# A change to a kernel

A Trainium2 kernel in raw Bass. Each change is traced through the code before it is run; then its result is given, and at the end why.

## The inputs

From the reference program:

~~~python
D_MODEL = 1024
BATCH = 1
SEQ = 256
DEPTH = 2
N_MIXERS = 2
MLA_HEADS = 8
MLA_Q_RANK = 384
MLA_KV_RANK = 256
MLA_NOPE_DIM = 128
MLA_ROPE_DIM = 64
MLA_V_DIM = 128
ROPE_THETA = 10000.0
MOBA_HEADS = 8
MOBA_HEAD_DIM = D_MODEL // MOBA_HEADS
MOBA_BLOCK = 256
MOBA_TOP_K = 3
REL_BUCKETS = 32
REL_MAX_DISTANCE = 1024
D_FF = 4 * D_MODEL
Q_BLOCK = 128
RMS_EPS = 1e-6
N_MLA_LAYERS = (DEPTH + 1) // 2
N_MOBA_LAYERS = DEPTH // 2
DEPTH_2 = 1
GRID_W = 64
CTX_LEN = 256
EPS = 1e-6
NA_HEADS = 8
HEAD_DIM = 64
NA_WIDTH = NA_HEADS * HEAD_DIM
NA_ROWS = 8
NA_COLS = 16
SSD_HEADS = 8
SSD_HEAD_DIM = 64
SSD_WIDTH = SSD_HEADS * SSD_HEAD_DIM
SSD_GROUPS = 2
SSD_STATE = 128
SSD_CONV = 3
SSD_CHUNK = 128
GN = SSD_GROUPS * SSD_STATE
XBC_WIDTH = SSD_WIDTH + 2 * GN
MIX_WIDTH = NA_WIDTH + SSD_WIDTH
IN_WIDTH = 3 * NA_WIDTH + SSD_WIDTH + XBC_WIDTH + 2 * SSD_HEADS
D_FF_2 = 2816
FFN_CONV = 3
_drawn_inputs = setup_inputs
def setup_inputs(seed=0):
    out = dict(first_inputs(seed))
    for name, value in second_inputs(seed + 1).items():
        if name != "x":
            out[name + "_2"] = value
    return out
def setup_inputs(seed=0):
    import zlib
    import numpy as np
    out = dict(_drawn_inputs(seed))
    spreads = {}
    factors = {'mla_q_a_norm': 5.154,
     'mla_kv_a_norm': 3.461,
     'mla_q_nope_norm': 5.835,
     'mla_q_rope_norm': 8.0,
     'mla_k_nope_norm': 7.248,
     'mla_k_rope_norm': 8.0,
     'moba_q_norm': 8.0,
     'moba_k_norm': 8.0,
     'ctx_2': 5.284,
     'ada_b_2': 4.563,
     'norm1_w_2': 3.671,
     'rpb_2': 8.0,
     'ssd_conv_b_2': 57.518,
     'a_log_2': 3.469,
     'ssd_d_2': 64.0,
     'ssd_norm_w_2': 5.502,
     'norm2_w_2': 3.37,
     'ffn_conv_b_2': 35.345}
    for name, (base, spread) in spreads.items():
        noise = np.random.default_rng([zlib.crc32(name.encode()), seed]).standard_normal(out[name].shape)
        drawn = base * np.exp(spread * noise) if base else spread * noise
        out[name] = __import__('jax').numpy.asarray(drawn.astype(out[name].dtype))
    for name, factor in factors.items():
        out[name] = (out[name] * factor).astype(out[name].dtype)
    return out
~~~

## The kernel

This version passes the check below. Parts that the changes do not touch are left out, as marked.

~~~python
import math
from contextlib import ExitStack
import numpy as np
import concourse.bass as bass
from concourse import mybir
F32 = mybir.dt.float32
F32R = mybir.dt.float32r
I32 = mybir.dt.int32
ALU = mybir.AluOpType
ACT = mybir.ActivationFunctionType
AX = mybir.AxisListType
P = 128
T = 256
D = 1024
KD = D // P
EPS = 1e-6
H = 8
QR, KVR, NOPE, ROPE, VD = 384, 256, 128, 64, 128
FF = 4096
BUCKETS = 32
# ... lines 21 to 24 left out
NEG = -1e30
SLOT = 2048
# ... lines 27 to 35 stand in the diff
        out[name] = at
        at += n
    out[None] = at
    return out
CA, RA, KA = starts(COLS), starts(ROWS), starts(CONSTS)
# ... lines 41 to 44 left out
def alternate(steps):
    seq = [(0, 0), (0, 1), (1, 0)]
    for s in range(1, steps):
# ... lines 48 to 54 stand in the diff
def plan():
    small, at = {}, 0
    for name, n in SMALL:
        small[name] = at
# ... lines 59 to 89 left out
MLPS = {"mlp0": "d0", "mlp1": "d1"}
GC, GU, RELEASED, SU = plan()
# ... lines 92 to 104 left out
def window_order():
# ... lines 106 to 114 left out
    for kind, i in seq:
        if kind != "O":
            units[(kind, i)] = n
            n += 1
    return seq, units
def spread(ap, at, n):
# ... lines 121 to 128 stand in the diff
        def sem(name):
            return stack.enter_context(nc.semaphore(name))
        raw = sbuf("raw", [P, 2, SLOT])
        split = sbuf("split", [P, 2, 2, SLOT], F32R)
        acts = sbuf("acts", [P, 2, 2, 2048], F32R)
        x = sbuf("x", [P, 2, D])
        work = sbuf("work", [P, 6144])
        bias = sbuf("bias", [P, 4096])
        gates = sbuf("gates", [P, 2, D])
        arena = sbuf("arena", [P, 14336])
        cols = sbuf("cols", [P, CA[None]])
        rows = sbuf("rows", [P, RA[None]])
        consts = sbuf("consts", [P, KA[None]])
# ... lines 142 to 148 stand in the diff
        sc = sbuf("sc", [P, 2, 8])
        ps = [stack.enter_context(nc.psum_tensor(f"bank{i}", [P, 512], F32)) for i in range(8)]
        def col(name, a=0, n=None):
            n = COLS[name] - a if n is None else n
            return cols[:, CA[name] + a:CA[name] + a + n]
        def row(name, a=0, n=None):
            n = ROWS[name] - a if n is None else n
            return rows[:, RA[name] + a:RA[name] + a + n]
        def const(name, a=0, n=None):
            n = CONSTS[name] - a if n is None else n
            return consts[:, KA[name] + a:KA[name] + a + n]
# ... lines 160 to 169 left out
        ident = const("ident")
        q0 = view(arena, 0, 2, H * 192)
        kv = view(arena, 3072, 2, H * 256)
        qnT = view(arena, 7168, H, T)
        knT = view(arena, 9216, H, T)
        qpT = view(arena, 11264, 4, T)
# ... lines 176 to 182 stand in the diff
        relu_t = view(arena, 0, 2, 512)
        square_t = view(arena, 1024, 2, 512)
        ctx = view(work, 0, 2, D)
        nqk = view(arena, 0, 2, 2 * NA)
# ... lines 187 to 201 left out
        select = arena[0:16, 0:2048]
# ... lines 203 to 206 left out
        gact = view(arena, 1024, 2, T)
        prod_t = view(arena, 2048, 2, T)
# ... lines 209 to 220 stand in the diff
        def act_pair(which, k, a, n):
            return tuple(acts[:, which, p, k * T + a:k * T + a + n] for p in range(2))
        x_in_sb = sem("x_loaded")
        ctx_in_sb = sem("ctx_loaded")
        params_in, consts_in_sb = sem("params_loaded"), sem("consts_loaded")
        select_in_sb = sem("select_loaded")
        rpb_loaded = sem("rpb_loaded")
        w_loaded = [sem(f"w_loaded{i}") for i in range(2)]
        hi_ready, lo_ready = sem("w_hi_ready"), sem("w_lo_ready")
        gemm_ready, down_used = sem("gemm_ready"), sem("chunk_used")
        out_hi, hidden_hi, glu_taps = sem("head_out_hi_ready"), sem("hidden_hi_ready"), sem("glu_outer_taps")
        down_loaded = [sem(f"glu_down_loaded{i}") for i in range(2)]
# ... lines 233 to 239 stand in the diff
        dve_step, pool_step = sem("dve_step"), sem("pool_step")
        normed = sem("rows_normed")
        x_normed = [sem(f"x_normed{t}") for t in range(2)]
        x_added, x_sq = sem("gated_product_added"), sem("x_squares_summed")
        latents_normed, heads_normed = sem("latents_normed"), sem("heads_normed")
        sq_ready, sq_used = sem("squares_ready"), sem("squares_used")
        angles, rotations = sem("angles_ready"), sem("rotations_ready")
        max_ready, exp_done, probs_ready = sem("max_ready"), sem("exp_done"), sem("probs_ready")
        silu_c, squared = sem("silu_c"), sem("relu_squared")
        ada_in = [sem(f"ada_in{i}") for i in range(2)]
        ada_used, ctx_terms = sem("ada_used"), sem("ctx_terms")
        means_ready, roots_ready = sem("means_ready"), sem("roots_ready")
        conv_mid, conv_act = sem("conv_centre"), sem("conv_activated")
        sp_abs, sp_exp, sp_u, sp_ln = (sem("softplus_" + n) for n in ("abs", "exp", "one_plus", "ln"))
        a_exp, dA_ready, ecum_ready = sem("a_exp"), sem("dA_ready"), sem("exp_cum")
        xw_ready, seg_exp = sem("xw_ready"), sem("seg_exp")
        w_mat, y_used, nqk_ready = sem("mask_matrix_ready"), sem("mask_matrix_used"), sem("nqk_rotated")
        glu_mid, glu_act = sem("glu_centre"), sem("glu_activated")
        out_ready, stored = sem("out_ready"), sem("stored")
        def gbank(u):
            return ps[u % 4]
        def sbank(u):
            return ps[4 + u % 4]
        def gemm_out(eng, u, i=None):
            eng.wait_ge(gemm_ready, u + 1 if i is None else 4 * i + (u + 1))
        def gemm_gone(eng, u):
            eng.wait_ge(gemm_free[u % 4], u // 4 + 1)
        def small_out(eng, u):
            eng.wait_ge(small_ready, u + 1)
        def small_gone(eng, u):
            eng.wait_ge(small_free[u % 4], u // 4 + 1)
# ... lines 271 to 273 left out
            def step(self, ins):
                ins.then_inc(self.sem, 1)
                self.n += 1
            def settle(self):
                self.eng.wait_ge(self.sem, self.n + self.turn)
# ... lines 279 to 285 left out
        def released(eng, c, i=None, per=0):
            kind, value = RELEASED[c]
# ... lines 288 to 301 left out
        def _(sp):
            sp.dma_start(x[:, :, :], x_in).then_inc(x_in_sb, 16)
            def load(name, j, i=None, pitch=0):
                c = GC[name] + j
                w, at = weights[name], j
# ... lines 307 to 348 left out
            def load_down(step, i=None):
                if i is not None or step >= 2:
                    sp.wait_ge(down_lo, step - 1 if i is None else 4 * i + (step - 1))
# ... lines 352 to 374 left out
        def _(pool):
            pool.memset(half[:, :], -0.5).then_inc(pool_step, 1)
            pool.wait_ge(pool_step, 1)
            def roots(first, last):
                for n in range(first, last):
# ... lines 380 to 402 stand in the diff
            roots(7, 9)
            for n in range(8):
# ... lines 405 to 407 left out
                pool.dma_start(bias[:, 2048 * u:2048 * u + 2048], weights["ada"][n + 2]).then_inc(ada_in[u], 16)
                acc, t = part[:, 12 + n // 2, :], [ctx_term(n, kk) for kk in range(4)]
                sums = [(t[0], t[0], t[1]), (t[2], t[2], t[3])] + ([(t[0], t[0], t[2]), (acc, acc, t[0])] if n % 2
                                                                   else [(acc, t[0], t[2])])
                for m, (dst, a, b) in enumerate(sums):
                    if m > 1:
                        pool.wait_ge(pool_step, CTX0 + 7 * (n // 2) + 3 * (n % 2) + m)
                    pool.tensor_tensor(dst, a, b, ALU.add).then_inc(pool_step, 1)
# ... lines 416 to 422 left out
        def _(pe):
            def small_start(u):
                if u >= 4:
                    pe.wait_ge(small_free[u % 4], u // 4)
            def gemm_start(u, i=None):
                if u >= 4:
                    pe.wait_ge(gemm_free[u % 4], u // 4 if i is None else i + u // 4)
            def weights_in(c, i=None, pitch=0):
                pe.wait_ge(lo_ready, c + 1 if i is None else pitch * i + (c + 1))
# ... lines 432 to 452 left out
            def rows_units(c, u, kts, width, piece, lhs, group=1, i=None, pitch=0):
                pieces = range(0, width, piece)
                for g in range(group):
                    weights_in(c + g, i, pitch)
                    w = slot(c + g, kts, width)
                    for m, a in enumerate(pieces):
                        for t in range(len(lhs)):
                            n = u + len(lhs) * m + t
                            if g == 0:
                                gemm_start(n, i)
                            for k in range(kts):
                                ins = product(gbank(n)[:, 0:piece], lhs[t](kts * g + k),
                                              tuple(p[:, k, a:a + piece] for p in w),
                                              g == 0 and k == 0, g == group - 1 and k == kts - 1)
                            if g == group - 1:
                                ins.then_inc(gemm_ready, 1)
                    if g < group - 1:
                        ins.then_inc(down_used, 1)
            def rows_gemm(name, chunks, kts, width, piece, lhs, group=1):
                per = len(lhs) * (width // piece)
                for j in range(0, chunks, group):
                    rows_units(GC[name] + j, GU[name] + per * (j // group), kts, width, piece, lhs, group)
            def rows_of(which, kts=0):
                return [lambda k, t=t: act_pair(which, kts + k, t * P, P) for t in range(2)]
# ... lines 477 to 484 left out
            def mlp(name, steps, tiles, turns, after=None):
                c0, u0, d0 = GC[name], GU[name], SU[MLPS[name]]
                seq = alternate(steps)
                def up(n, s, i=None):
                    weights_in(c0 + n, i, 8)
                    cols_unit(c0 + n, u0 + s, (0, 1), (0, 0), i)
                def down(n, s, i=None):
                    weights_in(c0 + n, i, 8)
                    pe.wait_ge(act_lo, LO0[name] + s + 1 if i is None else 4 * i + (LO0[name] + s + 1))
                    w = slot(c0 + n, tiles, D)
                    for half_ in range(2):
                        for t in range(2):
                            for k in range(tiles):
                                kt = (s % 2) * 2 + k
                                ins = product(sbank(d0 + 2 * half_ + t)[:, :], act_pair(1, kt, t * P, P),
                                              tuple(p[:, k, 512 * half_:512 * half_ + 512] for p in w),
                                              i is None and s == 0 and k == 0,
                                              i is None and s == steps - 1 and k == tiles - 1)
                            if i is None and s == steps - 1:
                                ins.then_inc(small_ready, 1)
                    if i is not None or s < steps - 1:
                        ins.then_inc(down_used, 1)
                for n in range(3):
                    if n == 2:
                        for u in range(d0, d0 + 4):
                            small_start(u)
                    (down if seq[n][0] else up)(n, seq[n][1])
                with pe.Fori(0, turns) as i:
                    for n in range(3, 11):
                        (down if seq[n][0] else up)(n, seq[n][1], i)
                for n in range(3 + 8 * turns, len(seq)):
# ... lines 516 to 521 stand in the diff
                    if kind == "S":
                        small_start(u)
                        scores(u, h)
                    elif kind == "P":
# ... lines 526 to 528 left out
                    else:
                        small_gone(pe, SU[name] + unit_c[("P", h)])
                        small_start(u)
                        pt = att[:, 2048 + 1024 * (h % 2):2048 + 1024 * (h % 2) + 384]
# ... lines 533 to 542 stand in the diff
                                    for a, f in enumerate(fs) for t in range(2)])
            for n in range(3):
                small_gone(pe, SU["cT"] + n)
            rows_gemm("mla_uq", 4, 3, 384, 384, rows_of(1))
# ... lines 547 to 561 left out
            def scores0(u, h):
# ... lines 563 to 567 left out
                pe.matmul(b[:, T:384], qpT[a:a + 64, h // 2, 0:P], kpT[a:a + 64, 0:P], start=False, stop=True)\
                    .then_inc(small_ready, 1)
# ... lines 570 to 794 left out
            d0 = SU["d2"]
# ... lines 796 to 798 left out
            def down(s, i=None):
                pe.wait_ge(act_lo, LO0["glu"] + s + 1 if i is None else 4 * i + (LO0["glu"] + s + 1))
                pe.wait_ge(down_lo, s + 1 if i is None else 4 * i + (s + 1))
                at = 2 * (s % 2)
                for half_ in range(2):
                    for t in range(2):
# ... lines 805 to 807 left out
                        if i is None and s == KF2 - 1:
                            ins.then_inc(small_ready, 1)
# ... lines 810 to 816 left out
            with pe.Fori(0, 5) as i:
                for s in range(1, 5):
                    up(s + 1, i)
                    down(s, i)
# ... lines 821 to 829 stand in the diff
                    return act.activation(out_, in_, ACT.Copy)
                return act.activation(out_, in_, ACT.Copy, scale=scale)
            def split_hi(c, i=None, pitch=0):
                loads = 16 * (c // 2 + 1)
                act.wait_ge(w_loaded[c % 2], loads if i is None else 8 * pitch * i + loads)
                n = chunk_width(c)
                copy(split[:, c % 2, 0, 0:n], raw[:, c % 2, 0:n]).then_inc(hi_ready, 1)
# ... lines 837 to 841 left out
            def empty(u, dst, n=512, scale=None, a=0):
                gemm_out(act, u)
                src = gbank(u)[:, a:a + n]
                copy(dst, src, scale).then_inc(gemm_free[u % 4], 1)
            def small_empty(u, dst, n=512, scale=None):
                small_out(act, u)
                copy(dst, sbank(u)[:, 0:n], scale).then_inc(small_free[u % 4], 1)
# ... lines 849 to 852 left out
            def pair_empty(u, dst, scale=None):
                small_out(act, u)
                copy(dst, halves(u), scale).then_inc(small_free[u % 4], 1)
# ... lines 856 to 871 left out
            def norm_second_tile(root):
                act.wait_ge(roots_ready, root)
                copy(xn[:, 1, :], x[:, 1, :], stat[:, 1:2]).then_inc(x_normed[1], 1)
# ... lines 875 to 880 left out
            def mlp(name, steps, turns, hidden, beside=None, peel=0):
                c0, seq = GC[name], alternate(steps)
                def chunk(n, i=None):
                    used(c0 + n, i, 8)
                    if not seq[n][0]:
                        hidden(seq[n][1], i)
                    if beside:
                        beside(n, i)
                for n in range(3 + 8 * peel):
                    chunk(n)
                with act.Fori(peel, turns) as i:
                    for n in range(3, 11):
# ... lines 893 to 912 stand in the diff
                    k = 2 * n + f
                    ins = copy(acts[:, 1, 0, k * T:(k + 1) * T], sbank(SU["cT"] + n)[:, f * T:(f + 1) * T],
# ... lines 915 to 920 stand in the diff
                    u, t, p = GU[name] + m, m % 2, m // 2
                    if m % per == 0 and (name, m) != ("mla_ukv", 4):
# ... lines 923 to 928 left out
                    sq = att[:, 512 * (n % 2):512 * (n % 2) + 2 * w].rearrange("p (a b) -> p a b", a=2)
                    act.activation(sq, src, ACT.Square).then_inc(sq_ready, 1)
# ... lines 931 to 936 stand in the diff
            for n in range(4):
                pair_empty(SU["kn"] + n, pair(knT, n), col("k_nope"))
            for n in range(2):
                pair_empty(SU["qp"] + n, pair(qpT, n))
            used(GC["mla_ukv"] + 1)
            def causal_attention(name, count):
                def probabilities(h):
                    b = h % 2
                    act.wait_ge(max_ready, count + h + 1)
                    for tile, a, n in ((1, 0, 256), (0, 256, 128)):
                        ins = act.activation(att[:, 1024 + 512 * b + a:1024 + 512 * b + a + n],
                                             att[:, 512 * b + a:512 * b + a + n], ACT.Exp,
                                             bias=stat[:, 56 + 2 * b + tile:57 + 2 * b + tile],
# ... lines 950 to 954 left out
                def head_out(h):
                    u = SU[name] + unit_c[("O", h)]
                    small_out(act, u)
                    copy(acts[:, 1, 0, h * T:(h + 1) * T], sbank(u)[:, 0:T]).then_inc(out_hi, 1)
                for h in range(H + 2):
                    if h < H:
                        probabilities(h)
                    if h >= 2:
# ... lines 963 to 983 stand in the diff
                    act.activation(relu_t[:, s % 2, :], gbank(u)[:, :], ACT.Relu).then_inc(gemm_free[u % 4], 1)
                    act.wait_ge(gemm_free[u % 4], u // 4 + 1 if i is None else i + (u // 4 + 1))
                    hi = acts[:, 1, 0, 512 * (s % 2):512 * (s % 2) + 512]
                    if name == "mlp0":
                        act.activation(hi, relu_t[:, s % 2, :], ACT.Square).then_inc(hidden_hi, 1)
                        return
                    act.activation(square_t[:, s % 2, :], relu_t[:, s % 2, :], ACT.Square).then_inc(squared, 1)
                    act.wait_ge(squared, s + 1 if i is None else 4 * i + (s + 1))
                    copy(hi, square_t[:, s % 2, :]).then_inc(hidden_hi, 1)
                mlp(name, 16, 3, hidden, beside, peel)
            project_to_x("mla_o")
# ... lines 995 to 1007 stand in the diff
                    used(c0 + j, i, 4)
# ... lines 1009 to 1058 left out
            for j in range(4):
# ... lines 1060 to 1062 left out
                for n in (2 * j, 2 * j + 1):
                    u, y, m = conv_units[n]
                    gemm_out(act, u)
                    act.activation(y, gbank(u)[:, 0:m], ACT.Identity, scale=col("conv_w", 3 * n + 1, 1),
                                   bias=col("conv_b", n, 1)).then_inc(conv_mid, 1)
# ... lines 1068 to 1103 left out
            for i in range(2 * H + 1):
                if i < 2 * H:
                    u = SU["na"] + unit_w[("S", i)]
                    act.wait_ge(max_ready, 2 * H + i + 1)
                    act.activation(att[:, 1024 + 512 * (i % 2):1536 + 512 * (i % 2)], sbank(u)[:, :], ACT.Exp,
                                   bias=stat[:, 56 + i % 2:57 + i % 2], accum_out=stat[:, 60 + i % 2:61 + i % 2])\
# ... lines 1110 to 1158 left out
        def _(v):
            st = Steps(v, dve_step)
            step, settle = st.step, st.settle
            roots = []
# ... lines 1163 to 1228 left out
            def scaled_lo(name, n, k0, tiles, gain, hi):
                u = SU[name] + n
                v.wait_ge(act_hi, hi)
                for a in range(tiles):
                    at = (k0 + a) * T
# ... lines 1234 to 1239 left out
            def add_units(units, ns, small=False, gate=None):
# ... lines 1241 to 1253 left out
                if gate is not None:
                    for n in ns:
                        half, t = n // 2, n % 2
                        dst = x[:, t, 512 * half:512 * (half + 1)]
                        v.tensor_tensor(dst, dst, att[:, 512 * n:512 * (n + 1)], ALU.add).then_inc(x_added, 1)
# ... lines 1259 to 1265 left out
            def mlp(name, steps, turns, per, hidden, beside=None, peel=0, after=None):
                c0, seq = GC[name], alternate(steps)
                def chunk(n, i=None):
                    used(c0 + n, i, 8)
                    if not seq[n][0]:
                        hidden(seq[n][1], i)
                    if beside:
                        beside(n, i)
                for n in range(3 + 8 * peel):
                    chunk(n)
                with v.Fori(peel, turns) as i:
                    st.enter(i, per, peel)
                    for n in range(3, 11):
                        chunk(n, i)
                st.leave(turns - peel)
                for n in range(3 + 8 * turns, len(seq) - 1):
# ... lines 1282 to 1295 stand in the diff
                step(v.tensor_scalar(ang[:, 32 * t:32 * t + 32], const("inv_freq"), posf[:, t:t + 1], None, ALU.mult))
            settle()
            step(v.tensor_scalar(turns, ang, 1.0 / (2 * math.pi), MAGIC, ALU.mult, ALU.add))
# ... lines 1299 to 1308 left out
            step(v.tensor_scalar(sines, ang, pi32, -pi32, ALU.min, ALU.max))
            settle()
            step(v.scalar_tensor_tensor(cosines, sines, -1.0, sines, ALU.mult, ALU.min))
# ... lines 1312 to 1317 stand in the diff
            for s_, (a, n) in enumerate(widths):
                for t in range(2):
# ... lines 1320 to 1332 left out
                step(v.scalar_tensor_tensor(kp[t], kp[t], stat[:, 6 + t:7 + t], row("k_rope"), ALU.mult, ALU.mult))
# ... lines 1334 to 1349 left out
            for n in range(16):
# ... lines 1351 to 1365 left out
                at = (8 if n < 8 else 40) + 8 * t + 2 * p
# ... lines 1367 to 1376 left out
            qp = qh[:, :, NOPE:192]
            step(v.tensor_tensor(qp, qp, spread(stat[:, 24:40], 1, ROPE), ALU.mult))
            settle()
            step(v.tensor_tensor(qp, qp, spread(row("q_rope"), 0, 16), ALU.mult))
# ... lines 1381 to 1397 left out
            def causal_attention(name, scale, bias_of, count):
# ... lines 1399 to 1418 left out
                def head_lo(h):
                    u = SU[name] + unit_c[("O", h)]
                    v.wait_ge(out_hi, count + h + 1)
                    v.tensor_tensor(acts[:, 1, 1, h * T:(h + 1) * T], sbank(u)[:, 0:T],
                                    acts[:, 1, 0, h * T:(h + 1) * T].bitcast(F32), ALU.subtract)\
                        .then_inc(small_free[u % 4], 1)
# ... lines 1425 to 1436 left out
            def square_relu(name):
                def hidden(s, i=None):
                    u, b = GU[name] + s, s % 2
                    if name == "mlp0":
                        v.wait_ge(gemm_free[u % 4], u // 4 + 1 if i is None else i + (u // 4 + 1))
                        step(v.tensor_tensor(square_t[:, b, :], relu_t[:, b, :], relu_t[:, b, :], ALU.mult))
                        settle()
                    v.wait_ge(hidden_hi, HID0[name] + s + 1 if i is None else 4 * i + (HID0[name] + s + 1))
                    v.tensor_tensor(acts[:, 1, 1, 512 * b:512 * b + 512], square_t[:, b, :],
# ... lines 1446 to 1481 stand in the diff
                    for m in range(j - 1, j + 1) if j % 2 else ():
                        v.wait_ge(sq_ready, 4 * i + (17 + m))
                        sq = att[:, 512 * (m % 2):512 * (m % 2) + 512].rearrange("p (a b) -> p a b", a=4)
                        v.tensor_reduce(stat[:, bass.ds(8 * i + (8 + 16 * (m % 2) + 4 * (m // 2)), 4)], sq, AX.X,
                                        ALU.add).then_inc(sq_used, 1)
# ... lines 1487 to 1491 left out
            for t in range(2):
                used(GC["qkv"] + 9 + t)
                qk = qkv[:, t, 0:2 * D].rearrange("p (h d) -> p h d", d=P)
                ins = v.tensor_tensor(qk, qk, spread(stat[:, 8 + 16 * t:24 + 16 * t], 1, P), ALU.mult)
                if t:
                    ins.then_inc(heads_normed, 1)
# ... lines 1498 to 1504 stand in the diff
            cols_out("m1", col("mlp_norm", 8, 8))
            used(GC["moba_o"] + 3)
# ... lines 1507 to 1509 left out
            def ada_half(n, i=None):
# ... lines 1511 to 1513 left out
                chunk, half_ = (n - 3) // 2, (n - 3) % 2
                v.wait_ge(ada_in[half_], 64 * k + 16 * (chunk + 1))
# ... lines 1516 to 1613 left out
            grid = const("grid")
# ... lines 1615 to 1664 left out
            for g in range(2):
# ... lines 1666 to 1668 left out
                upto, since = const("upto", 0, P), const("since", P, P)
# ... lines 1670 to 1746 left out
                step(v.tensor_tensor(heads(yrow[:, t, :]), heads(xsr[:, t, :]), spread(row("ssd_d"), 1, 64), ALU.mult))
# ... lines 1748 to 1820 left out
def t5_thresholds():
    n = np.arange(1, 4096)
    exact = BUCKETS // 2
    large = exact + (np.log(n.astype(np.float32) / np.float32(exact)) / np.float32(math.log(1024 / exact))
                     * np.float32(BUCKETS - exact)).astype(np.int32)
    bucket = np.where(n < exact, n, np.minimum(large, BUCKETS - 1))
    return np.array([0] + [n[bucket >= b][0] for b in range(1, BUCKETS)], np.float32)
def constants():
    i = np.arange(P)
    upto = (i[:, None] <= i[None, :]).astype(np.float32)
    one = np.ones((P, P), np.float32)
    c = np.zeros((P, KA[None]), np.float32)
    def put(name, a):
        c[:, KA[name]:KA[name] + CONSTS[name]] = a
# ... lines 1835 to 1842 left out
    tok = np.arange(T)
    freqs = np.float32(10000.0) ** (-np.arange(16, dtype=np.float32) / np.float32(16))
    ang = np.concatenate([(tok // 64).astype(np.float32)[:, None] * freqs, (tok % 64).astype(np.float32)[:, None] * freqs], 1)
# ... lines 1846 to 1852 stand in the diff
def kernel(**inputs):
    import concourse.bacc as bacc
# ... lines 1855 to 1864 left out
    def mlp(layer):
        parts = (chunks(g["mlp_w_in"][layer], KD, 256), chunks(g["mlp_w_out"][layer], 2, D))
        return np.stack([parts[down][step] for down, step in alternate(FF // 256)])
    ada = g["ada_w_2"][0].reshape(2, 4, P, 12, 512).transpose(3, 0, 2, 1, 4).reshape(24, P, 2048)
    weights = {
# ... lines 1870 to 1881 left out
    col = {
# ... lines 1883 to 1890 left out
        "fconv_w": g["ffn_conv_w_2"][0].reshape(3, KF2, P).transpose(2, 1, 0).reshape(P, 3 * KF2),
        "fconv_b": tiles(g["ffn_conv_b_2"]), "ssd_norm": tiles(g["ssd_norm_w_2"]),
# ... lines 1893 to 1899 stand in the diff
    wide = np.full((H, 15, 64 + 127), NEG, np.float32)
    wide[:, :, 48:79] = rpb
    col_start = np.clip(np.arange(64) - 8, 0, 48)
# ... lines 1903 to 1905 left out
        per_w[w, :, :, a:a + 16] = wide[:, :, 63 - w + a:63 - w + a + 16]
    rpb_l = np.empty((2, 64, 2, H, 4, 64), np.float32)
# ... lines 1908 to 1920 stand in the diff
    nc = bacc.Bacc("TRN2", target_bir_lowering=False, num_devices=1)
    arrays = {}
    def dram(name, a):
        arrays[name] = a
# ... lines 1925 to 1934 stand in the diff
~~~

## The check

Each version is built for the chip and then run in the instruction-level simulator with its race detector on. The run must end, and the outputs must be finite and agree with the reference within bounds. A version can fail by a data race, a semaphore race, a deadlock, NaN or inf, wrong values, a read of memory that it has not written, or a refusal by the build. The simulator fills memory that was never written with NaN and refuses most reads of bytes that still belong to an earlier tile.

## Change 1, to the kernel above

~~~diff
--- before.py
+++ after.py
@@ -27,9 +27,10 @@
 MAGIC = 12582912.0
 COLS = dict(attn_norm=16, mlp_norm=16, c_norm=5, q_nope=1, k_nope=1, moba_q=1, moba_k=1, norm1=8, norm2=8,
             ada_cols=32, conv_w=24, conv_b=8, fconv_w=3 * KF2, fconv_b=KF2, ssd_norm=4, c=8, c_ctx=8)
-ROWS = dict(q_rope=ROPE, k_rope=ROPE, table=BUCKETS * H, dt_bias=16, a_log=16, ssd_d=8)
-CONSTS = dict(ident=128, upto=256, since=256, after=128, before=128, ones=128, causal=384, grid=128, inv_freq=32,
-              thresholds=32)
+ROWS = dict(q_rope=ROPE, k_rope=ROPE, dt_bias=16, a_log=16, ssd_d=8)
+CONSTS = dict(ident=128, upto=256, since=256, after=128, before=128, ones=128, causal=384, grid=128, inv_freq=32)
+T5ROWS = 8
+T5N = T5ROWS * 384
 def starts(sizes):
     at, out = 0, {}
     for name, n in sizes.items():
@@ -48,7 +49,7 @@
         seq += [(0, s + 1)] if s + 1 < steps else []
         seq.append((1, s))
     return seq
-SMALL = [("h0", 4), ("cT", 3), ("kpe", 1), ("qn", 4), ("kn", 4), ("qp", 2), ("att0", 24), ("m0", 4), ("d0", 4),
+SMALL = [("t5a", 6), ("h0", 4), ("t5b", 18), ("cT", 3), ("kpe", 1), ("qn", 4), ("kn", 4), ("qp", 2), ("att0", 24), ("m0", 4), ("d0", 4),
          ("h1", 4), ("q1", 4), ("k1", 4), ("att1", 24), ("m1", 4), ("d1", 4), ("hx", 4), ("dtrow", 1),
          ("cum", 1), ("cumcol", 1), ("later", 1), ("xsrow", 5), ("state", 2), ("cb", 2),
          ("nq", 2), ("nk", 2), ("na", 32), ("seg", 8), ("yoff", 4), ("yT", 2), ("m2", 4), ("d2", 4)]
@@ -121,8 +122,8 @@
     dims = [list(x) for x in ap.ap]
     dims.insert(1 + at, [0, n])
     return bass.AP(ap.tensor, ap.offset, dims)
-def program(nc, weights, x_in, ctx_in, cols_in, rows_in, consts_in, select_in, pos_col_in, pos_row_in, rpb_in, gates_dram,
-            final_dram, out):
+def program(nc, weights, x_in, ctx_in, cols_in, rows_in, consts_in, select_in, pos_col_in, t5_pos_in, t5_cols_in, rpb_in, gates_dram,
+            final_dram, t5_dram, out):
     with ExitStack() as stack:
         def sbuf(name, shape, dt=F32):
             return stack.enter_context(nc.sbuf_tensor(name, shape, dt))
@@ -142,7 +143,9 @@
         stat = sbuf("stat", [P, 384])
         half = sbuf("half", [P, 48])
         posc = sbuf("posc", [P, 2], I32)
-        posr = sbuf("posr", [P, T], I32)
+        post = sbuf("post", [P, 448], I32)
+        t5c = sbuf("t5c", [P, 66])
+        t5w = sbuf("t5w", [P, 2, 32], F32R)
         posf = sbuf("posf", [P, 2])
         rot = sbuf("rot", [P, 2, 2, 32])
         adac = sbuf("adac", [P, 80])
@@ -176,7 +179,7 @@
         kpT = view(arena, 12288, T)
         kpe2 = view(arena, 12544, 2, 128)
         proj = view(arena, 7168, 2, 704)
-        dist, deltas = bias[:, 3072:3456], bias[:, 3840:4096]
+        posb, t5d = bias[:, 3072:3520], bias[:, 3776:3808]
         qkv = view(arena, 0, 2, 3 * D)
         q1T = view(arena, 6144, H, T)
         k1T = view(arena, 8192, H, T)
@@ -209,12 +212,12 @@
         final = arena[:, 8192:8192 + D]
         raw_down = view(arena, 4096, 2, D)
         split_down = acts[:, 1, :, 1024:2048]
-        def above(b):
-            return bias[:, 3456:3840] if b % 2 else arena[:, 12032:12416]
-        def t5_term(b, h):
-            at = 8192 + 384 * (5 * (b % 2) + h - 3)
-            return arena[:, at:at + 384]
-        CTX0 = 5 * (BUCKETS - 1) + 1
+        def t5_ind(b):
+            return acts[:, 1, :, :].rearrange("p a b -> p (a b)")[:, 0:T5N]
+        def t5_rows(b):
+            at = 8576 if b % 2 else 0
+            return arena[0:32, at:at + T5N]
+        CTX0 = 1
         def ctx_term(n, kk):
             at = (12288 if n % 2 else 2048) + 512 * kk
             return arena[:, at:at + 512]
@@ -233,7 +236,9 @@
         down_hi, down_lo, glu_used = sem("glu_down_hi"), sem("glu_down_lo"), sem("glu_down_used")
         act_hi, act_lo = sem("activation_hi_ready"), sem("activation_lo_ready")
         final_in, gates_in = sem("final_loaded"), sem("gates_loaded")
-        t5_start, t5_above, t5_terms = sem("t5_started"), sem("t5_above"), sem("t5_terms")
+        t5_pos_sb, t5_inds, t5_evicted = sem("t5_params_loaded"), sem("t5_indicators"), sem("t5_evicted")
+        t5_stored = [sem(f"t5_rows_stored{i}") for i in range(2)]
+        t5_bias_in = sem("t5_bias_loaded")
         gemm_free = [sem(f"gemm_free{i}") for i in range(4)]
         small_ready = sem("small_ready")
         small_free = [sem(f"small_free{i}") for i in range(4)]
@@ -380,23 +385,7 @@
                     a, b = ROOTS[n]
                     pool.wait_ge(means_ready, n + 1)
                     pool.tensor_tensor(stat[:, a:b], stat[:, a:b], half[:, 0:b - a], ALU.pow).then_inc(roots_ready, 1)
-            roots(0, 5)
-            pool.wait_ge(t5_start, 1)
-            def add_terms(b, i=None):
-                pool.wait_ge(t5_terms, b if i is None else 2 * i + b)
-                for h in range(3, H):
-                    acc = bias[:, 384 * h:384 * (h + 1)]
-                    pool.tensor_tensor(acc, acc, t5_term(b, h), ALU.add).then_inc(pool_step, 1)
-            with pool.Fori(0, (BUCKETS - 4) // 2) as i:
-                add_terms(1, i)
-                pool.wait_ge(pool_step, 10 * i + 6)
-                add_terms(2, i)
-                pool.wait_ge(pool_step, 10 * i + 11)
-            roots(5, 6)
-            for b in range(BUCKETS - 3, BUCKETS):
-                add_terms(b)
-                pool.wait_ge(pool_step, 5 * b + 1)
-            roots(6, 7)
+            roots(0, 7)
             pool.wait_ge(small_ready, SU["att1"] + 24)
             for j in range(2):
                 pool.dma_start(bias[:, 2048 * j:2048 * j + 2048], weights["ada"][j]).then_inc(ada_in[j], 16)
@@ -516,6 +505,14 @@
                     (down if seq[n][0] else up)(n, seq[n][1])
                     if after:
                         after(n)
+            def t5_products(b):
+                pe.wait_ge(t5_inds, b + 1)
+                for n in range(6):
+                    u = SU["t5b"] + 6 * (b - 1) + n if b else SU["t5a"] + n
+                    ind = t5_ind(b)[:, 512 * n:512 * (n + 1)]
+                    small_start(u)
+                    pe.matmul(sbank(u)[0:32, :], t5w[:, 0, :], ind, start=True, stop=False)
+                    pe.matmul(sbank(u)[0:32, :], t5w[:, 1, :], ind, start=False, stop=True).then_inc(small_ready, 1)
             def causal_attention(name, scores, value, count):
                 for kind, h in seq_c:
                     u = SU[name] + unit_c[(kind, h)]
@@ -533,10 +530,14 @@
                         pe.matmul(sbank(u)[:, 0:T], value(0, h), pt[:, 0:T], start=True, stop=False)
                         pe.matmul(sbank(u)[:, P:T], value(1, h), pt[:, T:384], start=False, stop=True)\
                             .then_inc(small_ready, 1)
+            t5_products(0)
             pe.wait_ge(consts_in_sb, 16)
             rows_to_cols("h0")
             pe.wait_ge(act_lo, LO["h0"])
-            rows_gemm("mla_in", 4, 4, 352, 352, rows_of(0), 2)
+            for j in range(2):
+                rows_units(GC["mla_in"] + 2 * j, GU["mla_in"] + 2 * j, 4, 352, 352, rows_of(0), 2)
+                t5_products(1 + j)
+            t5_products(3)
             pe.wait_ge(latents_normed, 1)
             for n, fs in enumerate(((0, 1), (2, 3), (4,))):
                 flip(SU["cT"] + n, [(T * a + P * t, proj[:, t, f * P:(f + 1) * P])
@@ -821,9 +822,11 @@
             down(KF2 - 1)
         @block.scalar
         def _(act):
+            act.dma_start(post[:, :], t5_pos_in).then_inc(t5_pos_sb, 16)
+            act.dma_start(t5c[:, :], t5_cols_in).then_inc(t5_pos_sb, 16)
             act.dma_start(consts[:, :], consts_in).then_inc(consts_in_sb, 16)
             for dst, src in ((cols[:, :], cols_in), (rows[:, :], rows_in),
-                             (posc[:, :], pos_col_in), (posr[:, :], pos_row_in)):
+                             (posc[:, :], pos_col_in)):
                 act.dma_start(dst, src).then_inc(params_in, 16)
             def copy(out_, in_, scale=None):
                 if scale is None:
@@ -893,20 +896,40 @@
                         chunk(n, i)
                 for n in range(3 + 8 * turns, len(seq) - 1):
                     chunk(n)
+            def t5_evict(b):
+                for n in range(6):
+                    u = SU["t5b"] + 6 * (b - 1) + n if b else SU["t5a"] + n
+                    small_out(act, u)
+                    if b >= 2 and n == 0:
+                        act.wait_ge(t5_stored[b % 2], 16 * (b // 2))
+                    act.activation(t5_rows(b)[:, 512 * n:512 * (n + 1)], sbank(u)[0:32, :], ACT.Identity,
+                                   bias=t5c[0:32, 65:66]).then_inc(small_free[u % 4], 1)
+            def t5_store(b):
+                for n in range(6):
+                    small_gone(act, SU["t5b"] + 6 * (b - 1) + n if b else SU["t5a"] + n)
+                act.dma_start(t5_dram[:, T5N * b:T5N * (b + 1)], t5_rows(b)).then_inc(t5_stored[b % 2], 16)
+            act.wait_ge(t5_pos_sb, 32)
+            t5_evict(0)
             split_hi(0)
             split_hi(1)
+            t5_store(0)
             cols_hi("h0")
-            act.wait_ge(params_in, 64)
+            act.wait_ge(params_in, 48)
             act.activation(sc[:, :, :], col("c", 0, 16).rearrange("p (a b) -> p a b", a=2), ACT.Silu)\
                 .then_inc(silu_c, 1)
             act.wait_ge(angles, 1)
-            act.activation(rot[:, :, :, :].rearrange("p a b c -> p (a b c)"), bias[:, 128:256], ACT.Sin)\
+            act.activation(rot[:, :, :, :].rearrange("p a b c -> p (a b c)"), bias[:, 3648:3776], ACT.Sin)\
                 .then_inc(rotations, 1)
             for n in range(4):
                 if n < 3:
                     used(GC["mla_in"] + n)
                 for t in range(2 * (n % 2)):
                     empty(GU["mla_in"] + n - 1 + t, proj[:, t, 352 * (n // 2):352 * (n // 2) + 352], 352)
+                if n % 2:
+                    t5_evict(1 + n // 2)
+                    t5_store(1 + n // 2)
+            t5_evict(3)
+            t5_store(3)
             for n, fs in enumerate((2, 2, 1)):
                 small_out(act, SU["cT"] + n)
                 for f in range(fs):
@@ -915,6 +938,7 @@
                                col("c_norm", k, 1))
                 ins.then_inc(act_hi, 1)
             used(GC["mla_in"] + 3)
+            act.wait_ge(t5_stored[0], 32)
             n = 0
             for name, dst, each, per in (("mla_uq", q0, 192, 2), ("mla_ukv", kv, 256, 4)):
                 for m in range(8):
@@ -931,6 +955,7 @@
                     copy(dst[:, t, 2 * each * p:2 * each * (p + 1)], gbank(u)[:, 0:2 * each])\
                         .then_inc(gemm_free[u % 4], 1)
                     n += 1
+            act.wait_ge(t5_stored[1], 32)
             small_empty(SU["kpe"], kpT, T)
             for n in range(4):
                 pair_empty(SU["qn"] + n, pair(qnT, n), col("q_nope"))
@@ -963,21 +988,14 @@
                         head_out(h - 2)
                     if 1 <= h <= H:
                         transposed(h - 1)
+            for g in range(4):
+                act.dma_start(bias[32 * g:32 * g + 32, 0:3072].rearrange("p (h c) -> p h c", h=H),
+                              t5_dram[8 * g:8 * g + 8, :].rearrange("h (r c) -> r h c", c=384))\
+                    .then_inc(t5_bias_in, 16)
             causal_attention("att0", 0)
             def all_used(name, n):
                 for j in range(n):
                     used(GC[name] + j)
-            def t5_terms_of(n, i=None):
-                b = n - 1
-                if b < 1:
-                    return
-                k = 0 if i is None else i
-                act.wait_ge(t5_above, 8 * k + b)
-                if b >= 2:
-                    act.wait_ge(pool_step, 40 * k + (5 * (b - 2) + 1))
-                for h in range(3, H):
-                    ins = copy(t5_term(b, h), above(b), deltas[:, bass.ds(8 * H * k + (H * b + h), 1)])
-                ins.then_inc(t5_terms, 1)
             def square_relu(name, beside=None, peel=0):
                 def hidden(s, i=None):
                     u = GU[name] + s
@@ -995,13 +1013,11 @@
             norm_second_tile(5)
             cols_hi("m0")
             used(GC["mla_o"] + 3)
-            square_relu("mlp0", t5_terms_of)
+            square_relu("mlp0")
             x_squares(SU["d0"], range(4), True)
             norm_second_tile(6)
             cols_hi("h1")
             used(GC["mlp0"] + 31)
-            t5_terms_of(BUCKETS - 1)
-            t5_terms_of(BUCKETS)
             c0, u0 = GC["qkv"], GU["qkv"]
             with act.Fori(0, 2) as i:
                 for j in range(4):
@@ -1282,14 +1298,36 @@
                     chunk(n)
                     if after:
                         after(n)
+            def t5_indicator(b):
+                if b:
+                    v.wait_ge(small_ready, SU["t5b"] + 6 * (b - 1) if b > 1 else SU["t5a"] + 6)
+                ind = t5_ind(b).rearrange("p (r c) -> p r c", c=384)
+                for half_, a, n in ((1, 0, 256), (0, 256, 128)):
+                    q = posb[:, 384 + 32 * half_ + T5ROWS * b:384 + 32 * half_ + T5ROWS * (b + 1)]
+                    ins = v.scalar_tensor_tensor(ind[:, :, a:a + n], spread(q, 1, n), t5c[:, 64:65],
+                                                 spread(posb[:, a:a + n], 0, T5ROWS), ALU.subtract, ALU.is_ge)
+                    if half_:
+                        step(ins)
+                    else:
+                        ins.then_inc(t5_inds, 1)
+            v.wait_ge(t5_pos_sb, 32)
+            step(v.tensor_copy(posb, post[:, :]))
+            step(v.tensor_tensor(t5d, t5c[:, 0:32], t5c[:, 32:64], ALU.subtract))
+            settle()
+            step(v.tensor_copy(t5w[:, 0, :], t5d))
+            settle()
+            step(v.tensor_tensor(t5w[:, 1, :], t5d, t5w[:, 0, :].bitcast(F32), ALU.subtract))
+            settle()
+            t5_indicator(0)
             v.wait_ge(x_in_sb, 16)
             norm_rows(x, xn, xn)
-            v.wait_ge(params_in, 64)
+            v.wait_ge(params_in, 48)
             v.wait_ge(consts_in_sb, 16)
             split_lo(0)
             cols_out("h0", col("attn_norm", 0, 8))
             split_lo(1)
-            ang, turns, cosines, sines = (bias[:, a:a + 64] for a in (0, 64, 128, 192))
+            t5_indicator(1)
+            ang, turns, cosines, sines = (bias[:, a:a + 64] for a in (3520, 3584, 3648, 3712))
             step(v.tensor_copy(posf[:, :], posc[:, :]))
             settle()
             for t in range(2):
@@ -1312,6 +1350,8 @@
             settle()
             v.tensor_scalar(cosines, cosines, math.pi / 2, None, ALU.add).then_inc(angles, 1)
             all_used("mla_in", 3)
+            t5_indicator(2)
+            t5_indicator(3)
             for u in range(4):
                 gemm_gone(v, GU["mla_in"] + u)
             widths = ((0, QR), (QR, KVR), (QR + KVR, ROPE))
@@ -1446,36 +1486,11 @@
                                     acts[:, 1, 0, 512 * b:512 * b + 512].bitcast(F32), ALU.subtract)\
                         .then_inc(act_lo, 1)
                 return hidden
-            table = row("table")
-            step(v.tensor_scalar(dist[:, 0:256], posr[:, :], -1.0, posf[:, 1:2], ALU.mult, ALU.add))
-            step(v.tensor_scalar(dist[:, 256:384], posr[:, 0:P], -1.0, posf[:, 0:1], ALU.mult, ALU.add))
-            step(v.tensor_tensor(deltas[:, H:], table[:, H:], table[:, 0:-H], ALU.subtract))
-            for h in range(H):
-                ins = v.tensor_scalar(bias[:, 384 * h:384 * h + 384], const("causal"), table[:, h:h + 1], None, ALU.add)
-                if h < H - 1:
-                    step(ins)
-            ins.then_inc(t5_start, 1)
-            v.wait_ge(t5_start, 1)
-            def bucket_step(b, i=None):
-                if b == 0:
-                    return
-                k = 0 if i is None else i
-                settle()
-                if b > 2:
-                    v.wait_ge(t5_terms, 8 * k + (b - 2))
-                v.tensor_scalar(above(b), dist, const("thresholds")[:, bass.ds(8 * k + b, 1)], None, ALU.is_ge)\
-                    .then_inc(t5_above, 1)
-                v.wait_ge(t5_above, 8 * k + b)
-                for h in range(3):
-                    acc = bias[:, 384 * h:384 * h + 384]
-                    step(v.scalar_tensor_tensor(acc, above(b), deltas[:, bass.ds(8 * H * k + (H * b + h), 1)], acc,
-                                                ALU.mult, ALU.add))
-            mlp("mlp0", 16, 3, 28, square_relu("mlp0"), bucket_step)
+            mlp("mlp0", 16, 3, 4, square_relu("mlp0"))
             add_units(SU["d0"], range(4), small=True)
             norm_x(2)
             cols_out("h1", col("attn_norm", 8, 8))
             used(GC["mlp0"] + 31)
-            bucket_step(BUCKETS - 1)
             with v.Fori(0, 2) as i:
                 for j in range(4):
                     used(GC["qkv"] + j, i, 4)
@@ -1498,7 +1513,7 @@
                 else:
                     step(ins)
             used(GC["qkv"] + 11)
-            v.wait_ge(pool_step, 5 * (BUCKETS - 1) + 1)
+            v.wait_ge(t5_bias_in, 64)
             causal_attention("att1", 1.0 / math.sqrt(P), lambda h: bias[:, 384 * h:384 * h + 384], H)
             project_to_x("moba_o")
             norm_x(3)
@@ -1846,7 +1861,6 @@
     grid = np.stack([np.cos(ang), np.sin(ang)], 1)
     put("grid", grid.reshape(2, P, 64).transpose(1, 0, 2).reshape(P, 128))
     put("inv_freq", np.float32(10000.0) ** (-np.arange(0, 64, 2, dtype=np.float32) / np.float32(64)))
-    put("thresholds", t5_thresholds())
     select = np.zeros((16, 16, P), np.float32)
     select[np.arange(16), np.arange(16)] = 1.0
     return c, select.reshape(16, 16 * P)
@@ -1893,7 +1907,7 @@
         "c": tiles(g["c_2"]), "c_ctx": tiles(g["c_ctx_2"]),
     }
     row = {
-        "q_rope": g["mla_q_rope_norm"], "k_rope": g["mla_k_rope_norm"], "table": g["rel_bias_table"],
+        "q_rope": g["mla_q_rope_norm"], "k_rope": g["mla_k_rope_norm"],
         "dt_bias": g["dt_bias_2"], "a_log": g["a_log_2"], "ssd_d": g["ssd_d_2"],
     }
     rpb = g["rpb_2"][0]
@@ -1908,13 +1922,29 @@
     for r in range(4):
         rpb_l[r % 2, :, r // 2] = per_w[:, :, 7 - r:11 - r, :]
     consts, select = constants()
+    table, pos = g["rel_bias_table"], g["positions"].reshape(T)
+    t5_cols = np.zeros((4, BUCKETS, 66), np.float32)
+    t5_pos = np.empty((4, BUCKETS, 448), np.int32)
+    t5_pos[:, :, :384] = np.concatenate([pos, pos[:P]])
+    t5_pos[:, BUCKETS - 1, :384] = -np.concatenate([np.arange(T), np.arange(P)])
+    t5_cols[:, :, 64] = np.append(t5_thresholds()[1:], 1.0)
+    for q in range(4):
+        t5_cols[q, :BUCKETS - 1, 8 * q:8 * q + 8] = table[1:]
+        t5_cols[q, :BUCKETS - 1, 32 + 8 * q:40 + 8 * q] = table[:-1]
+        t5_cols[q, BUCKETS - 1, 8 * q:8 * q + 8] = NEG
+        for m in range(2):
+            at = P * m + 32 * q
+            t5_pos[q, :, 384 + 32 * m:416 + 32 * m] = pos[at:at + 32]
+            t5_pos[q, BUCKETS - 1, 384 + 32 * m:416 + 32 * m] = -np.arange(at, at + 32)
+    t5_cols[0, :, 65] = np.tile(table[0], 4)
     rows_tiled = lambda a: np.ascontiguousarray(a.reshape(2, P, D).transpose(1, 0, 2))
     data = {
         "x": rows_tiled(g["x"][0]), "ctx": rows_tiled(g["ctx_2"][0]),
         "cols": np.ascontiguousarray(np.concatenate([col[k] for k in COLS], 1)),
         "rows": np.concatenate([row[k].reshape(-1) for k in ROWS])[None],
         "consts": consts, "select": select,
-        "pos_col": np.ascontiguousarray(g["positions"].reshape(2, P).T), "pos_row": g["positions"].reshape(1, T),
+        "pos_col": np.ascontiguousarray(g["positions"].reshape(2, P).T), "t5_pos": t5_pos.reshape(P, 448),
+        "t5_cols": t5_cols.reshape(P, 66),
         "rpb": np.ascontiguousarray(rpb_l.reshape(P, 4096)),
         "gates": np.ascontiguousarray(ada_b[[2, 5]].reshape(1, 2 * D)), "final": g["final_norm_w_2"].reshape(1, D),
     }
@@ -1925,10 +1955,11 @@
         return nc.dram_tensor(name, a.shape, mybir.dt.from_np(a.dtype), kind="ExternalInput").ap()
     w_aps = {k: dram("w_" + k, a) for k, a in weights.items()}
     d = {k: dram("in_" + k, a) for k, a in data.items()}
-    for k in ("rows", "pos_row", "gates", "final"):
+    for k in ("rows", "gates", "final"):
         d[k] = bass.AP(d[k].tensor, 0, [[0, P], [1, data[k].shape[1]]])
     out = nc.dram_tensor("out", (P, 2, D), F32, kind="ExternalOutput").ap()
-    program(nc, w_aps, d["x"], d["ctx"], d["cols"], d["rows"], d["consts"], d["select"], d["pos_col"], d["pos_row"],
-            d["rpb"], d["gates"], d["final"], out)
+    t5_dram = nc.dram_tensor("t5_rows", (32, 4 * T5N), F32, kind="Internal").ap()
+    program(nc, w_aps, d["x"], d["ctx"], d["cols"], d["rows"], d["consts"], d["select"], d["pos_col"],
+            d["t5_pos"], d["t5_cols"], d["rpb"], d["gates"], d["final"], t5_dram, out)
     got = run(nc, [arrays], core_ids=[0]).results[0]["out"]
     return np.ascontiguousarray(got.reshape(P, 2, D).transpose(1, 0, 2).reshape(1, T, D))
~~~

### Trace

1. Hunks in order.
   - ROWS loses `table`, CONSTS loses `thresholds`; T5N = 8*384 = 3072.
   - SMALL gains `t5a` (6) before `h0` and `t5b` (18) after it.
   - `program` takes `t5_pos_in`, `t5_cols_in`, `t5_dram`.
   - `posr` goes; `post`, `t5c`, `t5w` come.
   - `posb` = bias 3072:3520, `t5d` = bias 3776:3808.
   - `t5_ind` lies in acts[:,1]; `t5_rows` in arena[0:32] at 0 or 8576; CTX0 = 1.
   - Semaphores are renamed or added; the pool T5 work is removed.
   - PE gains `t5_products`; Act gains `t5_evict`, `t5_store` and four bias DMAs; DVE gains `t5_indicator`.
   - mlp0 `per` goes from 28 to 4; `params_in` waits drop to 48; the host data changes.

2. SBUF bytes per partition. The large buffers raw 16384, split 32768, acts 32768, x 8192, work 24576, bias 16384, gates 8192 and arena 57344 make 196608. The small ones: cols 916 (KF2 = 22 from width 2816), rows 672, consts 6272, stat 1536, half 192, posc 8, post 1792, t5c 264, t5w 256, posf 8, rot 512, adac 320, sc 64, together 12812. The total is 209420, against about 212,800 usable. Growth is 2312 - 1024 - 1024 - 128 = 136 bytes. It fits by about 3,400, more than any small padding.

3. Unit numbering. t5a is 0..5, h0 6..9, t5b 10..27, cT 28..30, kpe 31. From cT on, every unit moves by 24, a multiple of 4, so those keep their banks; h0 moves to banks 2,3,0,1 through `u % 4`. The h0 helper bodies are partly left out.

4. Indicator values. Partition 32q+b holds bucket b+1's threshold. `(q - t5c[:,64]) >= key` means query minus key >= threshold. half_ 1 covers columns 0:256 (second query tile, keys 0..255); half_ 0 covers 256:384, keys 0..127. That equals the removed `dist` layout. Row 31 holds negated indices and threshold 1.0: -q - 1 >= -k, so k > q, with weight NEG. The mask is right.

5. Weights. Output row 8q+h takes `table[1:] - table[:-1]` from partitions 32q..32q+30, zero elsewhere. t5c[8g+h,65] is table[0][h] through `np.tile(table[0], 4)`. Buckets telescope correctly. `t5w` hi and lo are each settled before the next read. NEG splits finitely; 0 times -1e30 is 0.

6. Operand legality. `spread(q,1,n)` gives [P,8,n]; `spread(posb,0,8)` gives [P,8,n]; the output slice is [P,8,n]. All SBUF inputs start at partition 0. The matmul is K=128, M=32, N=512: one bank. `t5_evict` reads PSUM 0:32 by ScalarE with a [32,1] bias and writes arena 0:32. ScalarE issues DMAs from SBUF and DRAM only.

7. Does PE see the half_ 1 write, when only half_ 0 increments `t5_inds`? The half_ 1 instruction is earlier on the same Vector queue, which the Trainium skill describes as strict FIFO, and the kernel's `heads_normed` relies on the same last-instruction signal with t = 0 before t = 1. The later completion covers the earlier write.

8. Reuse of acts[:,1]. Indicator 1 waits small_ready 6 (t5a finished). Indicator 2 waits 10+6 = 16, indicator 3 waits 22. Each is the count after the previous block's six units. The cT copies into acts[:,1,0] wait small_ready 29 or more, and PE issues cT after t5_products(3), with matmuls completing in order. Closed.

9. Deadlock on the first trips. PE products(0) needs only t5_inds 1, which DVE gives before norm_rows. Units 4 and 5 need banks 0 and 1 freed; Act does that in t5_evict(0), before split_hi(0). h0 units 6..9 need units 2..5 freed, by the same eviction. Unit 10 needs unit 6 freed, by DVE in `cols_out("h0")`.

10. Middle trips. Act at n=1 empties GEMM units 0,1, then evicts block 1; indicator 1 was issued by DVE before `all_used`. PE then runs chunks 2,3, whose splits precede. DVE passes `all_used` without block 2. Its indicator 2 needs count 16, and PE products(2) needs t5_inds 3. Act at n=3 empties units 2,3, then evicts block 2. Block 3's indicator needs 22, so units 20 and 21 need 16 and 17 evicted; Act does not wait on indicator 3 there. No cycle. `rows_units(GC+2*j, GU+2*j)` equals the old calls (per = 2, j//group = 0,1).

11. Store and staging. `t5_store(b)` waits small_gone for all six units: block 0 waits 1,1,1,1,2,2; block 1 (units 10..15) waits 3,3,4,4,4,4. The activations are complete before the DMA. Block 2 reuses arena 0 after t5_stored[0] >= 16, block 3 the odd place after t5_stored[1] >= 16. Each semaphore has one store in flight.

12. Arena overlap. The odd place is 8576..11648; proj ends at 7168+1408 = 8576. q0 writes (0..3072) follow t5_stored[0] >= 32. kv is 3072..7168, clear. qnT, knT and qpT writes follow t5_stored[1] >= 32. kpe2 at 12544 is clear. Where `xn` and `att` live is left out; work has 6144 columns, which would hold both, but this is not printed.

13. DRAM round trip. All 32 rows and 4*3072 columns are written. Source `h (r c) -> r h c` has r = 8b+r', giving bias partition 32g+r and head h. The four loads follow both waits at 32 on Act, so data has landed. Does anything live in bias 0:3072? Angles moved to 3520..3776, and the Sin reads 3648:3776 = cosines and sines. DVE waits t5_bias_in 64 before att1. Pool's ada DMA waits att1's last small unit, after those reads.

14. Removed waits. Pool's 155 steps go, so pool_step is 1 at the context work: CTX0 = 1 matches. `roots(0, 7)` keeps the order. mlp0 hidden has one step per s, four per turn, so `per` = 4 agrees with the old 28 - 8*3. The beside argument defaults to None. params_in now gets three DMAs, 48, at both printed waits. Further pool_step or params_in waits in left-out lines cannot be checked.

15. Host side. The call order matches the signature; `row` keys match ROWS; the `thresholds` put is gone along with its name. t5_pos reshapes to (128,448), t5_cols to (128,66).

16. Weighing. No printed line yields a fault. The riskiest new access is the arena staging reused by q0 and qnT, closed by `act.wait_ge(t5_stored[0], 32)` and `act.wait_ge(t5_stored[1], 32)`. The residue is the unseen `xn` placement and unseen count literals. The forecast is that the version passes.

Verdict before the run: it passes the check (chance of passing: 84 in 100).

### Result

The version passed the check. It also gave the right result on a Trainium2 chip.

## Why change 1 passed

A near version failed with a data race:

~~~text
RaceCondition: Single-core race (core 0)
WRITE(arena) without proper synchronization with prior op READ(arena) that updates t5_rows_stored0 to 32, but this WRITE only waited on t5_rows_stored0 >= 16. The prior op is SDMA packets on HWDGE queue of Activation (qActDynamicHW) engines 0,1,2,3,4,5,6,7,8,9,10,11,12,13,14,15 (#8 on engine 0).
Prior Instruction I-4966 : ACT DMACopy wait:S[small_free1]>=6 out=[dt.float32@t5_rows_set+6144:[[12288, 32], [1, 3072]]] in=[dt.float32@arena_set:[[14336, 32], [1, 3072]]] queue=qActDynamicHW mode=Copy oob_is_err=True cce_op=AluOpType.bypass single_packet=False ant_dge_precooked=True  update:S[t5_rows_stored0]+=16
[cut]
~~~

From that version to this one:

~~~diff
--- before.py
+++ after.py
@@ -939,4 +939,5 @@
                 ins.then_inc(act_hi, 1)
             used(GC["mla_in"] + 3)
+            act.wait_ge(t5_stored[0], 32)
             n = 0
             for name, dst, each, per in (("mla_uq", q0, 192, 2), ("mla_ukv", kv, 256, 4)):
@@ -955,4 +956,5 @@
                         .then_inc(gemm_free[u % 4], 1)
                     n += 1
+            act.wait_ge(t5_stored[1], 32)
             small_empty(SU["kpe"], kpT, T)
             for n in range(4):
@@ -987,6 +989,4 @@
                     if 1 <= h <= H:
                         transposed(h - 1)
-            for n in range(2):
-                act.wait_ge(t5_stored[n], 32)
             for g in range(4):
                 act.dma_start(bias[32 * g:32 * g + 32, 0:3072].rearrange("p (h c) -> p h c", h=H),
~~~

Block 2's rows are staged in `arena` columns 0 to 3071 of partitions 0 to 31, and `q0` later takes columns 0 to 3071. The store reads them by DMA, so Activation's program order does not protect them. The fixed code holds `q0` back with `act.wait_ge(t5_stored[0], 32)`. The odd place, 8576 to 11647, overlaps `qnT`, `knT` and `qpT`; `act.wait_ge(t5_stored[1], 32)` stands before their copies.

The near version had both waits only after those writes, just before the four bias loads. Its message names I-4966. The output offset 6144 is 2*3072, so this is block 2's store, and `small_free1` >= 6 matches its last unit, 21. The only earlier wait on that semaphore was 16, in `t5_evict(2)`, which covers block 0's store. The writer is cut off; it is likely the first `q0` copy in the `mla_uq` loop.

The rule comes from the message. The Trainium skill's DMA page supports it: only the full completion increment shows that a DMA has finished. The message shows only the even place. The race at the odd place is read from the code, not run alone. Whether the near version harms data on a chip is also not run.

The trace in hindsight. The forecast was right. Step 12 decided it: it pairs `q0` with `t5_stored[0]` >= 32 and `qnT`, `knT`, `qpT` with `t5_stored[1]` >= 32, the exact hazard of the near version. Step 11 had the reuse inside the staging right.

Step 5 has false words: "zero elsewhere". Partition 32q+31 of those columns holds NEG, -1e30, as step 4 needs for the mask.

Step 7 infers that the later completion covers the earlier write; the cited queue order alone does not state it. Steps 3, 12 and 14 left open the h0 helpers, the place of `xn` and `att`, and unseen `pool_step` or `params_in` counts. The simulator pass settles these for the checker, and the chip run gave the right result.

To carry over. When a change stages data in a reused SBUF buffer and stores it by DMA, find the first later write to each staged range and check that the store's full completion count is waited for before that write, not merely before the stored data is read back.
